# A change to a kernel

A Trainium2 kernel in raw Bass. Each change is traced through the code before it is run; then its result is given, and at the end why.

## The inputs

From the reference program:

~~~python
D_MODEL = 1024
BATCH = 1
SEQ = 512
DEPTH = 1
RET_HEADS = D_MODEL // 256
RET_QK_DIM = D_MODEL
RET_V_DIM = 2 * D_MODEL
RET_HEAD_QK = RET_QK_DIM // RET_HEADS
RET_HEAD_V = RET_V_DIM // RET_HEADS
RET_CHUNK = 128
ROPE_BASE = 10000.0
GN_EPS = 1e-5
CONV_DIM = D_MODEL
CONV_WIDTH = 31
LN_EPS = 1e-5
RMS_EPS = 1e-6
IN_SPLITS = (RET_QK_DIM, RET_QK_DIM, RET_V_DIM, RET_V_DIM, CONV_DIM, CONV_DIM, CONV_DIM, D_MODEL, D_MODEL)
IN_WIDTH = sum(IN_SPLITS)
MEM_LEN = 256
EPS = 1e-6
HEAD_DIM = 64
ATTN_WIDTH = D_MODEL // 2
ATTN_Q_HEADS = ATTN_WIDTH // HEAD_DIM
ATTN_KV_HEADS = 2
ATTN_REP = ATTN_Q_HEADS // ATTN_KV_HEADS
KV_WIDTH = ATTN_KV_HEADS * HEAD_DIM
WINDOW = 128
ATTN_BLOCK = 128
SGU_WIDTH = D_MODEL - ATTN_WIDTH
SGU_GROUP_DIM = 64
SGU_GROUPS = SGU_WIDTH // SGU_GROUP_DIM
SGU_CHUNK = 128
IN_WIDTH_2 = ATTN_WIDTH + 2 * KV_WIDTH + 2 * SGU_WIDTH
X_HEADS = 4
X_HEAD_DIM = D_MODEL // X_HEADS
N_GROUPS = 4
EXPERTS_PER_GROUP = 8
TOP_K = 2
MOE_BLOCK = 256
def setup_inputs(seed=0):
    out = dict(first_inputs(seed))
    for name, value in second_inputs(seed + 1).items():
        if name != "x":
            out[name + "_2"] = value
    return out
def setup_inputs(seed=0):
    import zlib
    import numpy as np
    out = dict(_drawn_inputs(seed))
    spreads = {}
    factors = {'conv_b': 4.25,
     'conv_ln_g': 4.19,
     'conv_ln_b': 8.0,
     'post_norm_g': 3.744,
     'q_norm_2': 2.953,
     'attn_sinks_2': 4.419,
     'sgu_norm_2': 4.14,
     'out_norm_sgu_2': 2.86,
     'norm_cross_2': 6.414,
     'norm_mem_2': 5.247,
     'cq_norm_2': 5.503,
     'ck_norm_2': 5.935,
     'norm_ffn_2': 8.0}
    for name, (base, spread) in spreads.items():
        noise = np.random.default_rng([zlib.crc32(name.encode()), seed]).standard_normal(out[name].shape)
        drawn = base * np.exp(spread * noise) if base else spread * noise
        out[name] = __import__('jax').numpy.asarray(drawn.astype(out[name].dtype))
    for name, factor in factors.items():
        out[name] = (out[name] * factor).astype(out[name].dtype)
    return out
~~~

## The kernel

This version passes the check below. Parts that the changes do not touch are left out, as marked.

~~~python
from contextlib import ExitStack
import concourse.bass as bass
import numpy as np
from concourse import mybir
P = 128
S = 512
D = 1024
MT = S // P
KT = D // P
HEADS, HQK, HV = 4, 256, 512
TAPS = 31
WIN_COLS = (1024, 1024, 2048, 2048, 1024, 1024, 1024, 1024, 1024)
OFF_Q, OFF_K, OFF_V, OFF_Z, OFF_UV, OFF_UG, OFF_ZC, OFF_GA, OFF_GB = [
    sum(WIN_COLS[:n]) for n in range(len(WIN_COLS))]
MEM, MM = 256, 2
AH, AD = 8, 64
XH, XD = 4, 256
GROUPS, PER_GROUP = 4, 8
# ... lines 19 to 32 left out
CONSTS = {}
# ... lines 34 to 67 left out
class Stage:
# ... lines 69 to 72 left out
    def place(self, k):
        return self.places[k]
    def before(self, k, i=0):
# ... lines 76 to 85 left out
        self.eng, self.sem, self.base, self.count = eng, sem, 0, 0
# ... lines 87 to 89 left out
    def wait(self, but=0):
        self.eng.wait_ge(self.sem, self.base + (self.count - but))
# ... lines 92 to 97 left out
def from_bank(first, uses):
    return [(first + k) % 8 for k in range(uses)]
# ... lines 100 to 103 left out
def head_banks(h):
    first, second = head_groups(h)
    ln = [("ln", (0, 3), 1)] if h == 0 else []
# ... lines 107 to 128 stand in the diff
CHUNK_PLAN = [
# ... lines 130 to 136 stand in the diff
def dense_pieces():
    first, chunk_of, ends = {}, [], {}
    def stage(name, per_chunk, last):
        first[name] = len(chunk_of)
        for j, n in enumerate(per_chunk):
            use = ("mix_rest", j - 3) if name == "mix" and j >= 3 else (name, j)
            chunk_of.extend((*use, k, k == n - 1) for k in range(n))
        ends.update({first[name] + p: fill for p, fill in last.items()})
    stage("conv", (2, 2, 1) * KT, {n: ("conv", n) for n in range(5 * KT)})
    stage("hq0", (4,), {3: ("hq0", 3)})
    for h in range(HEADS):
        more = h < HEADS - 1
        stage(f"head{h}", (4, 4, 4) if more else (4, 4),
              {3: (f"hv{h}", 3), 7: (f"hz{h}", 3)} | ({11: (f"hq{h + 1}", 3)} if more else {}))
# ... lines 151 to 156 stand in the diff
    return first, chunk_of, ends, used
PIECE, PIECE_CHUNK, PIECE_FILLS, PIECE_USES = dense_pieces()
# ... lines 159 to 163 left out
def build(nc, a, out):
    banks, chunks = stages(8, BANK_PLAN), stages(3, CHUNK_PLAN)
    ctx = ExitStack()
    with ctx:
        def sb(name, shape, dt=F32):
            return ctx.enter_context(nc.sbuf_tensor(name, shape, dt))
        def sem(name):
            return ctx.enter_context(nc.semaphore(name))
# ... lines 172 to 176 left out
        actT = act_parts[:, :].rearrange("p (h t n) -> p h t n", h=2, t=KT)
# ... lines 178 to 185 left out
        def cst(name, parts=P):
            lo, hi = CONSTS[name]
# ... lines 188 to 190 left out
        def carve(shape, at=None):
            n = int(np.prod(shape))
            lo = taken[0] if at is None else at
# ... lines 194 to 247 left out
        n_tok = carve([MT, D])
        sq_junk = carve([MT, 512])
        q_tok = carve([MT, 512])
        kv_tok = carve([MT, 256])
        u_tok = carve([MT, 512])
        g_tok = carve([MT, 512])
        attn_tok = carve([MT, 512])
# ... lines 255 to 260 left out
        sgu_junk = carve([512], at=2 * D + P + S + AD + AD + 512 + 8)
# ... lines 262 to 267 left out
        mem = carve([MM, D], at=0)
        memT = ring[:, 2, MM * D:MM * D + KT * MEM].rearrange("p (t n) -> p t n", t=KT)
        xv_tok = ring[:, 2, 0:MM * D].rearrange("p (m d) -> p m d", m=MM)
        xk_tok = carve([MM, D], at=MT * D + 7 * 1024)
        xkT = carve([KT, MEM], at=MT * D + 4 * D)
        taken[0] = MT * D + 10 * D
        cqn_row, ckn_row = carve([XD]), carve([XD])
        x_sq = carve([D])
        assert taken[0] <= ARENA - MT * D
        xq_tok = carve([MT, D], at=MT * D)
        xqT = carve([KT, S], at=0)
        xp_tok = carve([MT, XH, MEM], at=MT * D)
        xpT = carve([KT, S], at=MT * D + 6 * D)
# ... lines 281 to 327 left out
        ps = ctx.enter_context(nc.psum_tensor("ps", [P, 8, 512], F32))
        bank_filled = [sem(f"bank{b}_filled") for b in range(8)]
        bank_drained = [sem(f"bank{b}_drained") for b in range(8)]
        weights_landed = [sem(f"weights{s}_landed") for s in range(3)]
        weights_used = [sem(f"weights{s}_used") for s in range(3)]
# ... lines 333 to 351 left out
        ms_ready, rms_ready, x_ready = (sem(n) for n in ("ms_ready", "rms_ready", "x_ready"))
        x_rms_ready, in2_r_ready = sem("x_rms_ready"), sem("in2_r_ready")
        x_back, gains_in, x_tile_ready = sem("x_back"), sem("gains_in"), sem("x_tile_ready")
        row_ready, in2_ready, qk2_ready, qkT_ready = (sem(n) for n in (
            "rows_ready", "in2_ready", "qk2_ready", "qkT_ready"))
# ... lines 357 to 366 stand in the diff
        oh_ready, plan_col_ready, slot_oh_ready, plan_ready, slots_ready = (sem(n) for n in (
            "oh_ready", "plan_col_ready", "slot_oh_ready", "plan_ready", "slots_ready"))
# ... lines 369 to 383 left out
        st_ms, st_rms, st_r = mini(0, 32), mini(32, 32), mini(64, 32)
        bn6, mv, st_std = mini(96, 24), mini(120, 8), mini(128, 4)
        gn_r = mini(132, 4)
        mx, nmx, den = mini(136, 32), mini(168, 32), mini(200, 32)
# ... lines 388 to 396 left out
        mem_r = mini(478, MM)
# ... lines 398 to 400 left out
        in2_r = mini(508, MT)
        def tiles(w):
            return w.rearrange("(t p) n -> p t n", p=P)
# ... lines 404 to 419 left out
        def _(sp):
# ... lines 421 to 496 left out
            def project(stage, w, widths=None):
                at = 0
                for j, n in enumerate(widths or [512] * (w.shape[2] // 512)):
                    chunk(stage, j, lambda r: pair(r, w[:, :, at:at + n]))
                    at += n
            project("in2", tiles(a["w_in_2"]), (512, 256, 512, 512))
            sp.wait_ge(row_ready, MT)
            sp.dma_start(mem, a["mem_2"][0].rearrange("(m p) d -> p m d", p=P)).then_inc(mem_in, 16)
            sp.wait_ge(actT_ready, 6 * KT)
            for dst, v in ((qn_row, "q_norm_2"), (kn_row, "k_norm_2"), (sgun_row, "sgu_norm_2"), (sink_row, "attn_sinks_2")):
                sp.dma_start(dst, row(a[v]).partition_broadcast(P)).then_inc(gains_in, 16)
# ... lines 508 to 520 stand in the diff
                place, src = expert_place(j, odd), experts_w[j][bass.ds(expert, 1)].rearrange("o p n -> p (o n)")
                for n in range(2):
                    dst, half = place[:, n * 2048:(n + 1) * 2048], src[:, n * 2048:(n + 1) * 2048]
                    if used is not None:
                        sp.wait_ge(half_landed[2 * j + n], landed)
# ... lines 526 to 531 left out
                    sp.dma_start(dst, half).then_inc(half_landed[2 * j + n], 16)
            def ring_free(k):
                sp.wait_ge(weights_used[k], chunks["moe"].before(k))
# ... lines 535 to 539 left out
            sp.dma_start(wr[:, :, 0:GROUPS], tiles(a["w_router_group_2"])).then_inc(ffn_in, 16)
            for g in range(GROUPS):
                lo = 8 + g * PER_GROUP
                sp.dma_start(wr[:, :, lo:lo + PER_GROUP], tiles(a["w_router_expert_2"][g])).then_inc(ffn_in, 16)
# ... lines 544 to 553 left out
            sp.wait_ge(row_ready, 3 * MT)
            sp.dma_start(h3_rows.rearrange("(m p) d -> p m d", p=P), h3_tok).then_inc(h3_stored, 16)
            for m in range(MT):
                sp.wait_ge(bank_filled[banks["route"].place(m)], banks["route"].before(m) + 1)
# ... lines 558 to 581 left out
        def _(pe):
            def landed(stage, j, i=0):
                st = chunks[stage]
                pe.wait_ge(weights_landed[st.place(j)], (st.before(j, i) + 1) * 32)
                return ring[:, st.place(j), :]
            def bank(stage, k, i=0):
                st = banks[stage]
                n = st.before(k, i)
                if not (isinstance(n, int) and n == 0):
                    pe.wait_ge(bank_drained[st.place(k)], n)
                return ps[:, st.place(k), :]
            def filled(stage, k, last):
                last.then_inc(bank_filled[banks[stage].place(k)], 1)
# ... lines 595 to 598 left out
            def turn(stage, k, pieces, n=P, i=0):
                o = bank(stage, k, i)
                pe.nop().then_inc(settled, 1)
                for q, piece in enumerate(pieces):
                    rows = piece.shape[0]
                    f = int(np.prod(piece.shape[1:]))
                    mm = pe.transpose(o[0:f, q * n:q * n + rows], piece, ident[0:rows, 0:rows])
                filled(stage, k, mm)
            def project(stage, srcT, mtiles, widths, rows_wait=None):
                k = 0
                for j, n in enumerate(widths):
                    r = landed(stage, j)
                    w = r[:, 0:KT * n].rearrange("p (k n) -> p k n", k=KT)
                    for m in range(mtiles):
                        o = bank(stage, k)
                        mm = product(o[:, 0:n], [srcT[:, t, m * P:(m + 1) * P] for t in range(KT)],
                                     [w[:, t, :] for t in range(KT)])
                        mm.then_inc(bank_filled[banks[stage].place(k)], 1)
                        k += 1
            def split_product(o, lhs, rhs, start, stop):
                pe.matmul(o, lhs[1], rhs[0], start=start, stop=False)
                pe.matmul(o, lhs[0], rhs[1], start=False, stop=False)
                return pe.matmul(o, lhs[0], rhs[0], start=False, stop=stop)
            def hi_lo(v):
                return [v[:, h] for h in range(2)]
            def split(g):
                pe.wait_ge(dense_split, g + 1)
                return parts[:, g % 4]
            def piece_done(g, last):
                if g not in PIECE_FILLS:
                    last.then_inc(piece_used[g % 4], 1)
            def split_project(stage, widths, g, first_bank=0, ready=None, beside=None):
                k = first_bank
                for n in widths:
                    ks = 1024 // n
                    for q in range(KT // ks):
                        w = split(g).rearrange("p h (k n) -> p h k n", k=ks)
                        for m in range(MT):
                            o = bank(stage, k + m) if q == 0 else ps[:, banks[stage].place(k + m), :]
                            for c in range(ks):
                                t = q * ks + c
                                if ready is not None and k == first_bank and m == 0:
                                    pe.wait_ge(actT_ready, ready + t + 1)
                                mm = split_product(o[:, 0:n], hi_lo(actT[:, :, t, m * P:(m + 1) * P]),
                                                   hi_lo(w[:, :, c, :]), t == 0, t == KT - 1)
                            if q == KT // ks - 1:
                                filled(stage, k + m, mm)
                        piece_done(g, mm)
                        if beside is not None:
                            beside(q)
                        g += 1
                    k += MT
# ... lines 651 to 759 left out
            def turn_rows(stage, src, n):
                pe.wait_ge(row_ready, n * MT)
# ... lines 762 to 764 left out
            def scores(n):
# ... lines 766 to 773 left out
            def turn_qk(n):
# ... lines 775 to 778 left out
                if n == 1:
                    turn("qkT", 4, [kv_tok[:, m, 0:P] for m in range(MT)])
                    pe.wait_ge(mem_in, 16)
                for c in ((), (0, 1, 2), (3,), ())[n]:
                    turn("memT", c, [mem[:, m, (2 * c + q) * P:(2 * c + q + 1) * P] for q in range(2) for m in range(MM)])
            split_project("in2", (512, 256, 512), PIECE["in2"], ready=5 * KT)
            split_project("in2", (512,), PIECE["in2"] + 10, first_bank=3 * MT, beside=turn_qk)
            pe.wait_ge(qkT_ready, 5)
            scores(0)
# ... lines 788 to 802 stand in the diff
                o = bank("sgu", gp).rearrange("p (a c d) -> p a c d", a=2, c=MT)
                for c in range(2):
# ... lines 805 to 820 stand in the diff
                    pe.wait_ge(pT_ready, 4 * n + hd // 2 + 1)
                    halves = (0, 1) if n else (1,)
                    for w in halves:
                        mm = pe.matmul(o[:, hd * AD:(hd + 1) * AD], pT[:, 2 * hd + w, :],
# ... lines 825 to 831 stand in the diff
            for c in range(4):
                turn("xkT", c, [xk_tok[:, m, (2 * c + q) * P:(2 * c + q + 1) * P] for q in range(2) for m in range(MM)])
# ... lines 834 to 850 stand in the diff
                        hd = 2 * hp + c
# ... lines 852 to 864 stand in the diff
            pe.wait_ge(x_tile_ready, MT)
# ... lines 866 to 905 left out
            def up(stage, b, odd, i=0):
# ... lines 907 to 915 left out
                for n in range(2, 8):
# ... lines 917 to 920 left out
                    for c in range(2):
                        t = 2 * (n % 4) + c
                        half = slice(c * 512, (c + 1) * 512)
# ... lines 924 to 978 left out
        def _(act):
            own = Chain(act, act_own)
            def full(stage, k, i=0):
                st = banks[stage]
                act.wait_ge(bank_filled[st.place(k)], st.before(k, i) + 1)
                return ps[:, st.place(k), :]
            def drained(stage, k, ins):
                ins.then_inc(bank_drained[banks[stage].place(k)], 1)
            def release(stage, j):
                act.nop().then_inc(weights_used[chunks[stage].place(j)], 1)
            split_to = [0]
            def ahead(upto):
                for g in range(split_to[0], upto):
                    stage, j, k, _ = PIECE_CHUNK[g]
                    st = chunks[stage]
                    if k == 0:
                        act.wait_ge(weights_landed[st.place(j)], (st.before(j) + 1) * 32)
                    if g >= 4:
                        piece_released(act, g - 4)
                    act.copy(parts[:, g % 4, 0, :], ring[:, st.place(j), k * 1024:(k + 1) * 1024]).then_inc(dense_hi, 1)
                split_to[0] = max(upto, split_to[0])
            sets = [0]
            def roots(src, dst, eps_col, scale=1.0):
                sets[0] += 1
                act.wait_ge(ms_ready, sets[0])
                act.activation(dst, src, ACT.Sqrt, bias=eps[:, eps_col:eps_col + 1], scale=scale).then_inc(rms_ready, 1)
# ... lines 1005 to 1151 left out
            def take(stage, k, dst, func=ACT.Copy, done=None, n=512, mtiles=None, scale=None):
                o = full(stage, k)
                if mtiles and k % mtiles == mtiles - 1:
                    release(stage, k // mtiles)
                own(act.activation(dst, o[:, 0:n], func, **({} if scale is None else {"scale": scale})))
                own.wait()
                drained(stage, k, act.nop())
                if done is not None:
                    act.nop().then_inc(done, 1)
# ... lines 1161 to 1167 left out
            def x_squares(k):
                m = OUT_TILES[k]
                act.wait_ge(row_ready, k + 1)
                own(act.activation(squares, x[:, m, :], ACT.Square, accum_out=st_ms[:, MT + m:MT + m + 1]))
                own.wait()
                act.activation(st_rms[:, MT + m:MT + m + 1], st_ms[:, MT + m:MT + m + 1], ACT.Sqrt, bias=eps[:, 0:1],
                               scale=1.0 / D).then_inc(x_rms_ready, 1)
# ... lines 1175 to 1180 left out
            for k, m in enumerate(OUT_TILES):
                out_squares(MT + k, st_ms[:, m:m + 1])
                act.activation(st_rms[:, m:m + 1], st_ms[:, m:m + 1], ACT.Sqrt, bias=st_ms[:, 12 + m:13 + m],
                               scale=1.0 / D).then_inc(rms_ready, 1)
# ... lines 1185 to 1190 left out
            def take_turned():
                for r in range(4):
                    take("qkT", r, qT[:, r, :], done=qkT_ready)
                take("qkT", 4, kT[:, P:], done=qkT_ready)
                for c in range(4):
                    o = full("memT", c).rearrange("p (q n) -> p q n", q=2)
                    for q in range(2):
# ... lines 1198 to 1206 stand in the diff
                    ahead(PIECE["in2"] + in2_ahead[k])
                if k == 3 * MT:
                    take_turned()
                dst, n = ((q_tok, 512), (kv_tok, 256), (u_tok, 512), (g_tok, 512))[j]
                take("in2", k, dst[:, m, :], ACT.Gelu_apprx_tanh if j >= 2 else ACT.Copy, done=in2_ready, n=n,
                     scale=in2_r[:, m:m + 1])
# ... lines 1213 to 1235 stand in the diff
                    v = s_tok[n % 2][:, hd, :]
                    act.activation(v, v, ACT.Exp, bias=nmx[:, half + hd:half + hd + 1],
# ... lines 1238 to 1250 stand in the diff
            ahead(PIECE["xq"] + 2)
            for c in range(4):
                take("xkT", c, xkT[:, 2 * c:2 * c + 2, :].rearrange("p q n -> p (q n)"), done=xkT_ready)
            take_T("hqT", TAPS + 4)
# ... lines 1255 to 1287 stand in the diff
            def row_root(m):
                act.wait_ge(x_tile_ready, m + 1)
                own(act.activation(h3_tok[:, m, :], x[:, m, :], ACT.Square, accum_out=st_ms[:, m:m + 1]))
                own.wait()
                act.activation(st_rms[:, m:m + 1], st_ms[:, m:m + 1], ACT.Sqrt, bias=eps[:, 0:1], scale=1.0 / D).then_inc(rms_ready, 1)
# ... lines 1293 to 1301 left out
            def high(n, block, odd, used=None, ends=None):
# ... lines 1303 to 1308 left out
                act.copy(piece_parts(n)[:, 0, :], src[:, n % 4 * 1024:(n % 4 + 1) * 1024]).then_inc(piece_hi, 1)
# ... lines 1310 to 1320 left out
            def high_hidden(stage, i=0):
                o = full(stage, 3, i)
                act.copy(hidT[:, :, 0, :], o[:, 0:4 * SLOTS].rearrange("p (t n) -> p t n", t=4)).then_inc(hidT_hi, 1)
            def high_rows(stage, k, i=0):
                o = full(stage, k, i)
                act.copy(xg_rows, o[:, 0:KT // 2 * SLOTS].rearrange("p (t n) -> p t n", t=KT // 2)).then_inc(xg_rows_ready, 1)
                act.copy(xgT[:, :, 0, :], o.rearrange("p (t n) -> p t n", t=KT)).then_inc(xgT_hi, 1)
            def gate(stage, i=0):
                drained(stage, 1, act.activation(t_h[0:SLOTS, :], full(stage, 1, i)[0:SLOTS, :], ACT.Silu))
            def low_up(stage, i=0):
                act.copy(up_low[0:SLOTS, :], full(stage, 2, i)[SLOTS:2 * SLOTS, :]).then_inc(up_low_ready, 1)
# ... lines 1332 to 1370 left out
        def _(dve):
            own = Chain(dve, dve_own)
            def full(stage, k, i=0):
                st = banks[stage]
                dve.wait_ge(bank_filled[st.place(k)], st.before(k, i) + 1)
                return ps[:, st.place(k), :]
            def drained(stage, k, ins):
                ins.then_inc(bank_drained[banks[stage].place(k)], 1)
# ... lines 1379 to 1390 left out
            def reciprocals(lo, hi):
                sets[0] += 1
                dve.wait_ge(rms_ready, sets[0])
                own(dve.reciprocal(st_r[:, lo:hi], st_rms[:, lo:hi]))
                own.wait()
# ... lines 1396 to 1734 left out
            dve.nop().then_inc(vc_ready, 1)
            for c in range(2):
# ... lines 1737 to 1739 left out
                drained("sguw", c, dve.nop())
                dve.nop().then_inc(sguwT_ready, 1)
            def columns(v, n):
                lo = 16 * (n % 2)
# ... lines 1744 to 1763 left out
            for gp in range(4):
                o = full("sgu", gp).rearrange("p (a c d) -> p a c d", a=2, c=MT)
                for c in range(2):
                    g = 2 * gp + c
                    u = u_tok[:, :, g * AD:(g + 1) * AD]
                    own(dve.scalar_tensor_tensor(out=u, in0=o[:, c], scalar=sgub[:, g:g + 1], in1=u, op0=ALU.add, op1=ALU.mult))
                own.wait()
# ... lines 1771 to 1776 stand in the diff
                total, inv = columns(den, n)[0], columns(mx, n)[1]
                dve.wait_ge(sink_exp, n + 1)
                dve.wait_ge(p_ready, AH * (n + 1))
                own(dve.tensor_tensor(total, total, columns(nmx, n)[1], ALU.add))
                own.wait()
                own(dve.reciprocal(inv, total))
                for hp in range(4):
                    own(dve.tensor_copy(pT[:, 4 * hp:4 * hp + 4, :].rearrange("p a k -> p (a k)"), full(f"weights{n}", hp)))
# ... lines 1785 to 1805 stand in the diff
                    v = x[:, k % MT, (k // MT) * 512:(k // MT + 1) * 512]
# ... lines 1807 to 1810 left out
                    if tile_done is not None and k >= MT:
# ... lines 1812 to 1818 stand in the diff
            dve.nop().then_inc(ms_ready, 1)
            reciprocals(0, MM * XH)
            def scale_head(v, col, gain):
                own(dve.scalar_tensor_tensor(out=v, in0=v, scalar=st_r[:, col:col + 1], in1=gain, op0=ALU.mult, op1=ALU.mult))
# ... lines 1823 to 1826 left out
            dve.nop().then_inc(xk_ready, 1)
            add_out("out2", vc_ready)
            low_T("hqT", 8, TAPS + 4)
            mean_squares([x[:, m, :] for m in range(MT)], st_ms, x_sq)
            reciprocals(0, MT)
            own(dve.tensor_copy(in2_r, st_r[:, 0:MT]))
# ... lines 1833 to 1841 stand in the diff
                        own(dve.tensor_tensor_reduce(out=x_sq[:, k % 4 * XD:(k % 4 + 1) * XD], in0=v, in1=v, scale=1.0, scalar=0.0,
# ... lines 1843 to 1872 stand in the diff
            own(dve.memset(wr[:, :, GROUPS:8], 0.0))
            own.wait()
            own(dve.memset(no_group[:, GROUPS:8], -3.0e38))
            add_out("xout", x_tile_ready)
            dve.wait_ge(ffn_in, 16 * (2 + GROUPS))
            for m in range(MT):
# ... lines 1879 to 1884 left out
                dve.scalar_tensor_tensor(out=h3_tok[:, m, :], in0=x[:, m, :], scalar=st_r[:, m:m + 1], in1=ffn_row,
                                         op0=ALU.mult, op1=ALU.mult).then_inc(row_ready, 1)
# ... lines 1887 to 2018 left out
            moe = Chain(dve, dve_moe)
# ... lines 2020 to 2033 left out
                    moe(dve.tensor_tensor(y_blk[0:SLOTS, g * 512:(g + 1) * 512], full("moe", 4 + g, c)[0:SLOTS, :],
                                          y_low[0:SLOTS, g * 512:(g + 1) * 512], ALU.add))
# ... lines 2036 to 2039 left out
            def hidden(stage, b, i=0):
# ... lines 2041 to 2049 left out
                moe.wait()
# ... lines 2051 to 2088 left out
        def _(pool):
            own = Chain(pool, pool_own)
            split_to = [2]
            def lows(upto):
# ... lines 2093 to 2100 stand in the diff
                    if last:
                        pool.wait_ge(dense_split, g + 1)
                        pool.nop().then_inc(weights_used[st.place(j)], 1)
                split_to[0] = upto
# ... lines 2105 to 2117 left out
            for i in range(KT):
                lows(5 * i + 7)
                taps(i, 2, 5)
# ... lines 2121 to 2126 stand in the diff
            pairs = pool.snap(pool.value_load(n_pairs[0:1, 0:1], min_val=(EXPERTS - 1) // 2, max_val=(MAX_BLOCKS - 1) // 2))
            steps = pool.snap(pairs * 2 + 1)
# ... lines 2129 to 2145 left out
            def turned(stage, i=0):
                st = banks[stage]
                pool.wait_ge(bank_filled[st.place(0)], st.before(0, i))
# ... lines 2149 to 2181 left out
~~~

## The check

Each version is built for the chip and then run in the instruction-level simulator with its race detector on. The run must end, and the outputs must be finite and agree with the reference within bounds. A version can fail by a data race, a semaphore race, a deadlock, NaN or inf, wrong values, a read of memory that it has not written, or a refusal by the build. The simulator fills memory that was never written with NaN and refuses most reads of bytes that still belong to an earlier tile.

## Change 1, to the kernel above

~~~diff
--- before.py
+++ after.py
@@ -107,22 +107,20 @@
     qk = [(f"hq{h + 1}", first, 1)] if h < HEADS - 1 else []
     return [(f"hv{h}", first, 1), *ln, (f"hz{h}", second, 1), (f"hs{h}", first, 1), (f"ho{h}", second, 1), *qk,
             (f"ht{h}", second, 1)]
-MEMORY = (("xv", 0, 0), ("xv", 0, 1), ("xk", 0, 0), ("xk", 0, 1), ("xk", 1, 0), ("xk", 1, 1), ("xv_rest", 0, 0), ("xv_rest", 0, 1))
+MEMORY = (("xv", 0), ("xk", 0), ("xk", 1), ("xv_rest", 0))
 def attention_banks(n):
     more = n < MT - 1
-    return [*([(f"scores{n + 1}", (0, 1, 2, 3), 1)] if more else []), *([("mem1", (7,), 1)] if n == 0 else []),
-            (f"weights{n}", (4, 5, 6, 7), 1), *([(f"mem{n + 2}", (1,), 1)] if more else []), (f"attn{n + 1}", (0,), 1)]
+    return [*([(f"scores{n + 1}", (0, 1, 2, 3), 1)] if more else []), (f"weights{n}", (4, 5, 2, 3), 1), (f"attn{n + 1}", (4,), 1)]
 BANK_PLAN = [
     ("columns", 1, 1), ("hT", KT, 1), ("mod", (1,), 1), ("conv", [CONV_BANKS[(k + 1) % 6] for k in range(5 * KT)], 1), ("hq0", GROUP_A, 1),
     *[stage for h in range(HEADS) for stage in head_banks(h)],
     *[(f"mix{n}", GROUP_A + GROUP_B, 1) for n in range(2)], ("mix2", GROUP_A, 1), ("gate", GROUP_B[2:], 1), ("mix2b", GROUP_B, 1),
     ("out", GROUP_A + GROUP_B, 1),
-    ("h2T", KT, 1), ("in2", 16, 1), ("qkT", (0, 1, 2, 3, 0), 1), ("memT", (1, 2, 3, 0), 1), ("attn0", 4, 1), ("sguw", (6, 7), 1),
-    ("mem0", (5,), 1), ("sgu", (4, 6, 7, 5), 1), *[stage for n in range(MT) for stage in attention_banks(n)], ("mem5", (1,), 1),
+    ("h2T", KT, 1), ("in2", 16, 1), ("qkT", (0, 1, 2, 3, 0), 1), ("memT", (1, 2, 3, 0), 1), ("attn0", 4, 1), ("sguw", (4, 5), 1),
+    ("sgu", (4, 5, 2, 3), 1), *[(f"mem{j}", (6, 7), 1) for j in range(4)], *[stage for n in range(MT) for stage in attention_banks(n)],
     ("mixT", KT, 1), ("out2", 8, 1),
-    ("xkT", 4, 1), ("hqT", from_bank(4, KT), 1), ("xq", from_bank(5, 8), 1), ("xqT", (0, 1, 2, 3), 1),
-    ("mem6", (4,), 1), ("xqT_rest", (5, 6, 7, 0), 1),
-    ("xs", from_bank(1, 8), 1), ("mem7", (1,), 1), ("xpT", from_bank(2, 8), 1), ("xo", from_bank(1, 8), 1), ("xout", from_bank(2, 8), 1),
+    ("xkT", 4, 1), ("hqT", from_bank(4, KT), 1), ("xq", from_bank(5, 8), 1), ("xqT", (5, 6, 7, 0, 5, 6, 7, 0), 1),
+    ("xs", from_bank(1, 8), 1), ("xpT", from_bank(1, 8), 1), ("xo", from_bank(1, 8), 1), ("xout", from_bank(2, 8), 1),
     ("h3T", [4 + t % 4 for t in range(KT)], 1), ("route", 8, 1), ("moe0", (0,), 1), ("moe_first", 4, 1),
     ("moe", 6, 1),
 ]
@@ -130,7 +128,7 @@
     ("ada", 4, 1), ("conv", [(k + 1) % 3 for k in range(3 * KT)], 1), ("hq0", (1,), 1), *[(f"head{h}", (2, 0, 1), 1) for h in range(HEADS - 1)],
     (f"head{HEADS - 1}", (2, 0), 1),
     ("mix", (1, 2, 0), 1), ("gate", (1, 2), 1), ("mix_rest", (0, 1, 2), 1), ("out", 2, 1), ("in2", (2, 0, 1, 0), 1),
-    ("xv", (1,), 1), ("xk", (0, 1), 1), ("out2", (0, 1), 1), ("xq", (0, 1), 1), ("xv_rest", (0,), 1), ("xout", (1, 0), 1), ("moe", 3, 1),
+    ("xv", (1,), 1), ("xk", (0, 1), 1), ("xv_rest", (0,), 1), ("out2", (1, 0), 1), ("xq", (1, 0), 1), ("xout", (1, 0), 1), ("moe", 3, 1),
 ]
 def mix_use(n, k):
     return ("mix2b", k - 4) if n == 2 and k >= 4 else (f"mix{n}", k)
@@ -151,6 +149,9 @@
     stage("mix", (4,) * 6, {8 * n + 4 * j + 3: mix_use(n, 4 * j + 3) for n in range(3) for j in range(2)})
     stage("out", (4, 4), {3: ("out", 3), 7: ("out", 7)})
     stage("in2", (4, 2, 4, 4), {3: ("in2", 3), 5: ("in2", 7), 9: ("in2", 11), 13: ("in2", 15)})
+    stage("xv", (4,), {3: ("mem0", 1)})
+    stage("xk", (4, 4), {3: ("mem1", 1), 7: ("mem2", 1)})
+    stage("xv_rest", (4,), {3: ("mem3", 1)})
     for name in ("out2", "xq", "xout"):
         stage(name, (4, 4), {3: (name, 3), 7: (name, 7)})
     used = [sum(1 for p in range(g % 4, g + 1, 4) if p not in ends) for g in range(len(chunk_of))]
@@ -357,10 +358,10 @@
         smax_ready, p_ready, pT_ready = (sem(n) for n in ("smax_ready", "p_ready", "pT_ready"))
         sguw_in, sguwT_ready, vc_ready, actT_ready = (sem(n) for n in (
             "sguw_in", "sguwT_ready", "vc_ready", "actT_ready"))
-        mem_in, memT_ready, xkv_ready, xk_ready, xkT_ready = (sem(n) for n in (
-            "mem_in", "memT_ready", "xkv_ready", "xk_ready", "xkT_ready"))
-        xq_in, xq_ready, xqT_ready, xmax_ready, sink_exp, xp_ready, xpT_ready = (sem(n) for n in (
-            "xq_in", "xq_ready", "xqT_ready", "xmax_ready", "sink_exp", "xp_ready", "xpT_ready"))
+        mem_in, memT_hi, memT_ready, xkv_ready, xk_ready, xkT_ready = (sem(n) for n in (
+            "mem_in", "memT_hi_ready", "memT_ready", "xkv_ready", "xk_ready", "xkT_ready"))
+        xq_in, xqT_ready, xmax_ready, sink_exp, xexp_ready, xp_ready, xpT_ready = (sem(n) for n in (
+            "xq_in", "xqT_ready", "xmax_ready", "sink_exp", "xexp_ready", "xp_ready", "xpT_ready"))
         ffn_in, h3_stored, gate_in, gate_ready = (sem(n) for n in (
             "ffn_in", "h3_stored", "gate_in", "gate_ready"))
         h3T_even = sem("h3T_even_ready")
@@ -508,13 +509,13 @@
             sp.wait_ge(weights_used[2], chunks["moe"].before(2))
             sp.dma_start(sgu_w, a["sgu_w_2"].rearrange("g i j -> i g j")).then_inc(sguw_in, 16)
             project("xv", tiles(a["w_cv_2"])[:, :, 0:512])
-            for stage, w in (("xk", "w_ck_2"), ("out2", "w_out_2")):
-                project(stage, tiles(a[w]))
+            project("xk", tiles(a["w_ck_2"]))
+            project("xv_rest", tiles(a["w_cv_2"])[:, :, 512:])
+            project("out2", tiles(a["w_out_2"]))
             sp.wait_ge(actT_ready, 7 * KT)
             for dst, v in ((cqn_row, "cq_norm_2"), (ckn_row, "ck_norm_2")):
                 sp.dma_start(dst, row(a[v]).partition_broadcast(P)).then_inc(mem_in, 16)
             project("xq", tiles(a["w_cq_2"]))
-            project("xv_rest", tiles(a["w_cv_2"])[:, :, 512:])
             project("xout", tiles(a["w_co_2"]))
             experts_w = [a[n].rearrange("e (p t) f -> e p (t f)", p=P) for n in ("w1_2", "w3_2", "w2_2")]
             def expert_weights(j, expert, odd, landed=None, used=None):
@@ -788,15 +789,20 @@
             pe.wait_ge(sguw_in, 16)
             for c in range(2):
                 turn("sguw", c, [sgu_w[:, 4 * c + g, :] for g in range(4)])
-            def memory(u):
-                stage, j, m = MEMORY[u]
-                w = landed(stage, j).rearrange("p (k n) -> p k n", k=KT)
-                o = bank(f"mem{u}", 0)
-                for t in range(KT):
-                    pe.wait_ge(memT_ready, t + 1)
-                    mm = pe.matmul(o, memT[:, t, m * P:(m + 1) * P], w[:, t, :], start=t == 0, stop=t == KT - 1)
-                filled(f"mem{u}", 0, mm)
-            memory(0)
+            def memory(*pieces):
+                for u in pieces:
+                    j, q = u // 4, u % 4
+                    w = split(PIECE["xv"] + u).rearrange("p h (k n) -> p h k n", k=2)
+                    for m in range(MM):
+                        o = ps[:, banks[f"mem{j}"].place(m), :] if q else bank(f"mem{j}", m)
+                        for c in range(2):
+                            t = 2 * q + c
+                            pe.wait_ge(memT_ready, t + 1)
+                            mm = split_product(o, hi_lo(actT[:, :, t, m * P:(m + 1) * P]), hi_lo(w[:, :, c, :]), t == 0, t == KT - 1)
+                        if q == 3:
+                            filled(f"mem{j}", m, mm)
+                    piece_done(PIECE["xv"] + u, mm)
+            memory(0, 1, 2)
             pe.wait_ge(sguwT_ready, 2)
             pe.wait_ge(vc_ready, 1)
             for gp in range(4):
@@ -805,16 +811,16 @@
                     g = 2 * gp + c
                     mm = pe.matmul(o[:, c], sgu_wT[:, g, :], g_tok[:, :, g * AD:(g + 1) * AD], start=True, stop=True)
                 filled("sgu", gp, mm)
+            memory(3)
+            beside_scores, beside_weights = ((4, 5), (7,), (10, 11), ()), ((6,), (8, 9), (12,), (13,))
             for n in range(MT):
                 if n < MT - 1:
                     scores(n + 1)
-                if n == 0:
-                    memory(1)
+                memory(*beside_scores[n])
                 for hp in range(4):
                     pe.wait_ge(p_ready, AH * n + 2 * (hp + 1))
                     turn(f"weights{n}", hp, [s_tok[n % 2][:, 2 * hp + c, w * P:(w + 1) * P] for c in range(2) for w in range(2)])
-                if n < MT - 1:
-                    memory(n + 2)
+                memory(*beside_weights[n])
                 o = bank(f"attn{n + 1}", 0)
                 for hd in range(AH):
                     v = hd // 4
@@ -825,7 +831,7 @@
                                        kv_tok[:, n - 1 + w, P + v * AD:P + (v + 1) * AD],
                                        start=(w == halves[0]), stop=(w == 1))
                 filled(f"attn{n + 1}", 0, mm)
-            memory(5)
+            memory(14, 15)
             turn_rows("mixT", n_tok, 2)
             split_project("out2", (512, 512), PIECE["out2"], ready=6 * KT)
             pe.wait_ge(xk_ready, 1)
@@ -834,17 +840,11 @@
             pe.wait_ge(vc_ready, 1 + MT)
             for t in range(KT):
                 turn("hqT", t, [x[:, m, t * P:(t + 1) * P] for m in range(MT)])
-            split_project("xq", (512, 512), PIECE["xq"], ready=7 * KT)
-            for half, stage in enumerate(("xqT", "xqT_rest")):
-                pe.wait_ge(xq_ready, 1 + half)
-                for c in range(4):
-                    t = 4 * half + c
-                    turn(stage, c, [xq_tok[:, m, t * P:(t + 1) * P] for m in range(MT)])
-                if half == 0:
-                    memory(6)
-            pe.wait_ge(xkT_ready, 4)
-            pe.wait_ge(xqT_ready, KT)
-            for m in range(MT):
+            def turn_queries(half, m):
+                pe.wait_ge(xq_in, half * MT + m + 1)
+                turn("xqT", half * MT + m, [xq_tok[:, m, t * P:(t + 1) * P] for t in range(4 * half, 4 * half + 4)])
+            def memory_scores(m):
+                pe.wait_ge(xqT_ready, MT + m + 1)
                 for hp in range(2):
                     o = bank("xs", 2 * m + hp).rearrange("p (a k) -> p a k", a=2)
                     for c in range(2):
@@ -852,13 +852,24 @@
                         mm = product(o[:, c, :], [xqT[:, 2 * hd + q, m * P:(m + 1) * P] for q in range(2)],
                                      [xkT[:, 2 * hd + q, :] for q in range(2)])
                     filled("xs", 2 * m + hp, mm)
-            memory(7)
-            pe.wait_ge(xp_ready, MT * XH)
+            def turn_weights(m):
+                for hp in range(2):
+                    pe.wait_ge(xp_ready, m * XH + 2 * hp + 2)
+                    turn("xpT", 2 * m + hp, [xp_tok[:, m, 2 * hp + c, w * P:(w + 1) * P] for c in range(2) for w in range(2)])
+            split_project("xq", (512,), PIECE["xq"], ready=7 * KT)
+            split_project("xq", (512,), PIECE["xq"] + 4, first_bank=MT, beside=lambda q: turn_queries(0, q))
+            for m in range(MT):
+                turn_queries(1, m)
+            pe.wait_ge(xkT_ready, 4)
+            for m in range(MT):
+                memory_scores(m)
+                if m == MT - 2:
+                    turn_weights(0)
+            for m in range(1, MT):
+                turn_weights(m)
             pe.wait_ge(xkv_ready, 8)
-            for k in range(2 * XH):
-                turn("xpT", k, [xp_tok[:, m, k // 2, (k % 2) * P:(k % 2 + 1) * P] for m in range(MT)])
             for t in range(KT):
-                pe.wait_ge(xpT_ready, 2 * (t // 2 + 1))
+                pe.wait_ge(xpT_ready, 2 * MT - 1 + t // 4)
                 filled("xo", t, product(bank("xo", t), [xv_tok[:, w, t * P:(t + 1) * P] for w in range(MM)],
                                         [xpT[:, 2 * (t // 2) + w, :] for w in range(MM)]))
             split_project("xout", (512, 512), PIECE["xout"], ready=8 * KT)
@@ -1198,9 +1209,7 @@
                         own(act.activation(memT[:, 2 * c + q, :], o[:, q, :], ACT.Copy, scale=cols[:, 2 * c + q, TAPS + 5:TAPS + 6]))
                     own.wait()
                     drained("memT", c, act.nop())
-                    for q in range(2):
-                        act.nop().then_inc(memT_ready, 1)
-            in2_ahead = {0: 7, 4: 9, 8: 13, 12: 14}
+            in2_ahead = {0: 7, 4: 9, 8: 13, 12: 14, 13: 16, 14: 17}
             for k in range(16):
                 j, m = k // MT, k % MT
                 if k in in2_ahead:
@@ -1213,23 +1222,17 @@
                 if k in (MT - 1, 2 * MT - 1):
                     cnt_ = MT * (AH if k < MT else 2)
                     roots(st_ms[:, 0:cnt_], st_rms[:, 0:cnt_], 0, 1.0 / AD)
+            ahead(PIECE["xv"] + 4)
+            for t in range(0, KT, 2):
+                act.copy(actT[:, 0, t:t + 2, 0:MEM], memT[:, t:t + 2, :]).then_inc(memT_hi, 2)
             roots(st_ms[:, 0:MT + MM], st_rms[:, 0:MT + MM], 0, 1.0 / 512)
-            def memory(u):
-                stage, j, m = MEMORY[u]
-                half = 1 if stage == "xv_rest" else j
-                dst = (xk_tok if stage == "xk" else xv_tok)[:, m, half * 512:(half + 1) * 512]
-                o = full(f"mem{u}", 0)
-                if m == MM - 1:
-                    release(stage, j)
-                own(act.activation(dst, o, ACT.Copy, scale=mem_r[:, m:m + 1]))
-                own.wait()
-                drained(f"mem{u}", 0, act.nop())
-                act.nop().then_inc(xkv_ready, 1)
-            act.wait_ge(vc_ready, 1)
-            memory(0)
-            for n in range(MT):
-                if n == 1:
-                    memory(1)
+            def memory(j):
+                stage, half = MEMORY[j]
+                half = 1 if stage == "xv_rest" else half
+                for m in range(MM):
+                    dst = (xk_tok if stage == "xk" else xv_tok)[:, m, half * 512:(half + 1) * 512]
+                    take(f"mem{j}", m, dst, done=xkv_ready, scale=mem_r[:, m:m + 1])
+            def exps(n):
                 act.wait_ge(smax_ready, n + 1)
                 half = 16 * (n % 2)
                 for hd in range(AH):
@@ -1238,13 +1241,25 @@
                                    accum_out=den[:, half + hd:half + hd + 1]).then_inc(p_ready, 1)
                 sinkx = nmx[:, half + AH:half + 2 * AH]
                 act.activation(sinkx, sinkx, ACT.Exp).then_inc(sink_exp, 1)
-                if n == 0:
-                    roots(st_ms[:, MT:2 * MT], st_rms[:, MT:2 * MT], 0, 1.0 / 512)
-                else:
-                    memory(n + 1)
+            act.wait_ge(vc_ready, 1)
+            ahead(PIECE["xv"] + 7)
+            exps(0)
+            memory(0)
+            roots(st_ms[:, MT:2 * MT], st_rms[:, MT:2 * MT], 0, 1.0 / 512)
+            ahead(PIECE["xv"] + 9)
+            exps(1)
+            ahead(PIECE["xv"] + 11)
+            memory(1)
+            ahead(PIECE["xv"] + 12)
+            exps(2)
+            ahead(PIECE["xv"] + 15)
+            memory(2)
+            ahead(PIECE["xv"] + 16)
+            exps(3)
+            ahead(PIECE["out2"] + 2)
+            roots(st_ms[:, 0:MT], st_rms[:, 0:MT], 0, 1.0 / 512)
             ahead(PIECE["out2"] + 4)
-            roots(st_ms[:, 0:MT], st_rms[:, 0:MT], 0, 1.0 / 512)
-            memory(5)
+            memory(3)
             take_T("mixT", TAPS + 6)
             ahead(PIECE["out2"] + 8)
             roots(st_ms[:, 0:MM * XH], st_rms[:, 0:MM * XH], 0, 1.0 / XD)
@@ -1255,33 +1270,46 @@
             ahead(PIECE["xq"] + 4)
             roots(st_ms[:, 0:MT], st_rms[:, 0:MT], 0, 1.0 / D)
             act.wait_ge(in2_r_ready, 2)
-            for k in range(8):
-                if k % MT == 0:
-                    ahead(PIECE["xq"] + 7 + k)
-                take("xq", k, xq_tok[:, k % MT, (k // MT) * 512:(k // MT + 1) * 512], done=xq_in,
-                     scale=in2_r[:, k % MT:k % MT + 1])
-                if k % MT == MT - 1:
-                    lo = k // MT * 2 * MT
-                    roots(st_ms[:, lo:lo + 2 * MT], st_rms[:, lo:lo + 2 * MT], 0, 1.0 / XD)
-            for half, stage in enumerate(("xqT", "xqT_rest")):
-                for c in range(4):
-                    take(stage, c, xqT[:, 4 * half + c, :], done=xqT_ready)
-                if half == 0:
-                    memory(6)
-            for m in range(MT):
+            def take_queries(half):
+                ahead(PIECE["xq"] + 7 + MT * half)
+                for m in range(MT):
+                    take("xq", MT * half + m, xq_tok[:, m, half * 512:(half + 1) * 512], done=xq_in, scale=in2_r[:, m:m + 1])
+            def take_turned_queries(half):
+                for m in range(MT):
+                    o = full("xqT", MT * half + m).rearrange("p (t n) -> p t n", t=4)
+                    own(act.copy(xqT[:, 4 * half:4 * half + 4, m * P:(m + 1) * P], o))
+                    own.wait()
+                    drained("xqT", MT * half + m, act.nop())
+                    act.nop().then_inc(xqT_ready, 1)
+            def memory_exps(m):
                 for hp in range(2):
                     act.wait_ge(xmax_ready, 2 * m + hp + 1)
                     o = full("xs", 2 * m + hp).rearrange("p (a k) -> p a k", a=2)
                     for c in range(2):
                         hd = m * XH + 2 * hp + c
+                        r = 2 * MT * hp + 2 * m + c
                         own(act.activation(xp_tok[:, m, 2 * hp + c, :], o[:, c, :], ACT.Exp, bias=nmx[:, hd:hd + 1],
-                                           accum_out=den[:, hd:hd + 1]))
+                                           scale=st_r[:, r:r + 1], accum_out=den[:, hd:hd + 1]))
                     own.wait()
                     drained("xs", 2 * m + hp, act.nop())
-                act.nop().then_inc(xq_in, 1)
-            memory(7)
-            for k in range(8):
-                take("xpT", k, xpT[:, k, :], done=xpT_ready)
+                act.nop().then_inc(xexp_ready, 1)
+            def take_turned_weights(m):
+                for hp in range(2):
+                    o = full("xpT", 2 * m + hp).rearrange("p (k n) -> p k n", k=4)
+                    own(act.copy(xpT[:, 4 * hp:4 * hp + 4, m * P:(m + 1) * P], o))
+                    own.wait()
+                    drained("xpT", 2 * m + hp, act.nop())
+                    act.nop().then_inc(xpT_ready, 1)
+            for half in range(2):
+                take_queries(half)
+                take_turned_queries(half)
+            roots(st_ms[:, 0:4 * MT], st_rms[:, 0:4 * MT], 0, 1.0 / XD)
+            for m in range(MT):
+                memory_exps(m)
+                if m == MT - 2:
+                    take_turned_weights(0)
+            for m in range(1, MT):
+                take_turned_weights(m)
             take_T("xo", None)
             ahead(PIECE["xout"] + 8)
             own(act.activation(table_col, eps[:, 0:1], ACT.Sqrt))
@@ -1771,6 +1799,9 @@
                 drained("sgu", gp, dve.nop())
             mean_squares([u_tok[:, m, :] for m in range(MT)], st_ms[:, MT:2 * MT], sgu_junk)
             reciprocals(MT, 2 * MT)
+            def sgu_rows():
+                for m in range(MT):
+                    own(dve.tensor_scalar(n_tok[:, m, 512:], u_tok[:, m, :], st_r[:, MT + m:MT + m + 1], None, ALU.mult))
             for n in range(MT):
                 if n < MT - 1:
                     window_max(n + 1)
@@ -1785,21 +1816,20 @@
                     own.wait()
                     drained(f"weights{n}", hp, dve.nop())
                     dve.nop().then_inc(pT_ready, 1)
+                if n == MT - 1:
+                    sgu_rows()
                 o = full(f"attn{n + 1}", 0).rearrange("p (h d) -> p h d", d=AD)
                 own(dve.tensor_tensor(attn_tok[:, n, :].rearrange("p (h d) -> p h d", d=AD), o,
                                       inv.unsqueeze(2).to_broadcast([P, AH, AD]), ALU.mult))
                 own.wait()
                 drained(f"attn{n + 1}", 0, dve.nop())
-                own(dve.tensor_tensor_reduce(out=sgu_junk, in0=attn_tok[:, n, :], in1=attn_tok[:, n, :], scale=1.0, scalar=0.0,
+                own(dve.tensor_tensor_reduce(out=sgu_junk if n < MT - 1 else sq_junk[:, 0, :], in0=attn_tok[:, n, :], in1=attn_tok[:, n, :], scale=1.0, scalar=0.0,
                                              op0=ALU.mult, op1=ALU.add, accum_out=st_ms[:, n:n + 1]))
                 own.wait()
             dve.nop().then_inc(ms_ready, 1)
             reciprocals(0, MT)
             for m in range(MT):
-                own(dve.tensor_scalar(n_tok[:, m, 0:512], attn_tok[:, m, :], st_r[:, m:m + 1], None, ALU.mult))
-            own.wait()
-            for m in range(MT):
-                dve.tensor_scalar(n_tok[:, m, 512:], u_tok[:, m, :], st_r[:, MT + m:MT + m + 1], None, ALU.mult).then_inc(row_ready, 1)
+                dve.tensor_scalar(n_tok[:, m, 0:512], attn_tok[:, m, :], st_r[:, m:m + 1], None, ALU.mult).then_inc(row_ready, 1)
             low_T("mixT", 7, TAPS + 6)
             def add_out(stage, tile_done=None):
                 for k in range(8):
@@ -1812,7 +1842,7 @@
                         dve.nop().then_inc(tile_done, 1)
                 dve.nop().then_inc(x_ready, 1)
             dve.wait_ge(mem_in, 48)
-            own(dve.tensor_scalar(cqn_row, cqn_row, XD ** -0.5, None, ALU.mult))
+            own(dve.scalar_tensor_tensor(out=ckn_row, in0=cqn_row, scalar=XD ** -0.5, in1=ckn_row, op0=ALU.mult, op1=ALU.mult))
             dve.wait_ge(xkv_ready, 6)
             for m in range(MM):
                 head_squares(xk_tok[:, m, :], XH, XD, st_ms[:, XH * m:XH * (m + 1)], x_sq)
@@ -1833,9 +1863,9 @@
             own.wait()
             dve.nop().then_inc(in2_r_ready, 1)
             for half in range(2):
-                dve.wait_ge(xq_in, MT * (half + 1))
                 lo = half * 2 * MT
                 for m in range(MT):
+                    dve.wait_ge(xq_in, MT * half + m + 1)
                     for c in range(2):
                         v = xq_tok[:, m, (2 * half + c) * XD:(2 * half + c + 1) * XD]
                         k = 2 * m + c
@@ -1843,30 +1873,30 @@
                                                      op0=ALU.mult, op1=ALU.add, accum_out=st_ms[:, lo + k:lo + k + 1]))
                     if m % 2:
                         own.wait()
-                dve.nop().then_inc(ms_ready, 1)
-                reciprocals(lo, lo + 2 * MT)
-                for m in range(MT):
-                    for c in range(2):
-                        hd = 2 * half + c
-                        scale_head(xq_tok[:, m, hd * XD:(hd + 1) * XD], lo + 2 * m + c, cqn_row)
-                own.wait()
-                dve.nop().then_inc(xq_ready, 1)
-            for m in range(MT):
+            dve.nop().then_inc(ms_ready, 1)
+            reciprocals(0, 4 * MT)
+            def memory_max(m):
                 for hp in range(2):
-                    hd = m * XH + 2 * hp
+                    hd, r = m * XH + 2 * hp, 2 * MT * hp + 2 * m
                     o = full("xs", 2 * m + hp).rearrange("p (a k) -> p a k", a=2)
                     own(dve.tensor_reduce(mx[:, hd:hd + 2], o, AX.X, ALU.max))
                     own.wait()
-                    own(dve.tensor_scalar(nmx[:, hd:hd + 2], mx[:, hd:hd + 2], -1.0, None, ALU.mult))
+                    own(dve.scalar_tensor_tensor(out=nmx[:, hd:hd + 2], in0=mx[:, hd:hd + 2], scalar=-1.0, in1=st_r[:, r:r + 2],
+                                                 op0=ALU.mult, op1=ALU.mult))
                     own.wait()
                     dve.nop().then_inc(xmax_ready, 1)
-            for m in range(MT):
-                dve.wait_ge(xq_in, 8 + m + 1)
+            def memory_weights(m):
+                dve.wait_ge(xexp_ready, m + 1)
                 own(dve.reciprocal(mx[:, m * XH:(m + 1) * XH], den[:, m * XH:(m + 1) * XH]))
                 own.wait()
                 for hd in range(XH):
                     v = xp_tok[:, m, hd, :]
                     dve.tensor_scalar(v, v, mx[:, m * XH + hd:m * XH + hd + 1], None, ALU.mult).then_inc(xp_ready, 1)
+            for m in range(MT):
+                memory_max(m)
+                if m:
+                    memory_weights(m - 1)
+            memory_weights(MT - 1)
             low_T("xo", 9, None)
             full("xout", 0)
             own(dve.memset(no_group, 0.0))
@@ -2093,8 +2123,6 @@
                 for g in range(split_to[0], upto):
                     stage, j, k, last = PIECE_CHUNK[g]
                     st = chunks[stage]
-                    if g == PIECE["out2"]:
-                        pool.wait_ge(pT_ready, 4 * (MT - 1) + 1)
                     pool.wait_ge(dense_hi, g + 1)
                     pool.tensor_tensor(parts[:, g % 4, 1, :], ring[:, st.place(j), k * 1024:(k + 1) * 1024],
                                        parts[:, g % 4, 0, :].bitcast(F32), ALU.subtract).then_inc(dense_split, 1)
@@ -2121,6 +2149,13 @@
                 lows(5 * i + 8)
                 taps(i, 5, POOL_TAPS)
                 lows(5 * i + 9)
+            lows(PIECE["xv"] + 2)
+            for lo, hi in ((0, 2), (2, 4), (4, KT)):
+                pool.wait_ge(memT_hi, hi)
+                pool.tensor_tensor(actT[:, 1, lo:hi, 0:MEM], memT[:, lo:hi, :], actT[:, 0, lo:hi, 0:MEM].bitcast(F32),
+                                   ALU.subtract).then_inc(memT_ready, hi - lo)
+                if hi == 4:
+                    lows(PIECE["xv"] + 3)
             lows(len(PIECE_CHUNK))
             pool.wait_ge(h3_stored, 16)
             pool.wait_ge(plan_ready, 1)
~~~

### Trace

1. Hunks in order.
 - Plans: MEMORY becomes four halves. Memory projections move to banks 6,7; weights{n} uses 4,5,2,3; attn{n+1} uses 4; sguw uses 4,5; sgu uses 4,5,2,3. xqT becomes eight uses on 5,6,7,0,5,6,7,0, and xpT starts at bank 1.
 - Chunk plan: xv_rest moves before out2; out2 and xq become (1, 0).
 - dense_pieces: 16 new pieces (xv 4, xk 8, xv_rest 4).
 - Semaphores: adds memT_hi and xexp_ready, drops xq_ready.
 - SP: xv_rest is loaded before out2.
 - PE: memory() on split pieces through actT; turn_queries beside the second xq half; memory_scores and turn_weights.
 - Act: memT high halves into actT, exps/memory order, take_queries, take_turned_queries, memory_exps, take_turned_weights.
 - DVE: sgu_rows early, junk target at n=3, gains folded into ckn_row, q scaling folded into the exp, memory_max and memory_weights.
 - Pool: a wait on pT_ready is removed; memT low halves are added.

2. Piece arithmetic. A chunk is KT*512 = 4096 columns, so 4 pieces of 1024, each two k-tiles of 512. `w = split(PIECE["xv"] + u).rearrange("p h (k n) -> p h k n", k=2)` fits, with t = 2q + c covering 0..7. PE takes u in the order 0,1,2 | 3 | 4,5 | 6 | 7 | 8,9 | 10,11 | 12 | 13 | 14,15, which is monotone. Fills at xv+3, xk+3, xk+7 and xv_rest+3 name ("mem{j}", 1), the last `filled` of each j. The indices close.

3. memT through actT. Is actT still read by in2 when Act overwrites columns 0:MEM? The copies follow the loop over k = 0..15, and `take("in2", 15)` waits for the final in2 fill. The PSUM page of the Trainium skill states that matmuls start and complete in program order, so every in2 read is over. memT_hi reaches 2,4,6,8. Pool waits 2,4,8 and raises memT_ready by 2,2,4, giving 8. PE waits t+1. The next writer, `take_T("mixT", ...)`, follows memory(3) on Act, which waits for the last mem3 fill. Closed.

4. Pool start. `lows(PIECE["xv"] + 2)` needs dense_hi for xv+1. in2_ahead at k=13 gives in2+16, and in2 has 14 pieces, so this covers xv and xv+1. Those need in2+10 and in2+11 released, which the last in2 group does after its q=0 and q=1. `ahead(PIECE["xv"] + 4)` then needs in2+13, filled by k=15. No cycle.

5. Attention interleave. Act runs ahead(xv+7), exps(0), memory(0). xv+6 needs xv+2, consumed before sgu. mem0 fills at memory(3), after sgu, which waits on DVE work preceding the n loop. ahead(xv+9) needs xv+4, consumed after scores(1). ahead(xv+11) needs xv+6, consumed after weights0, whose p_ready of 8 came from exps(0). memory(1) needs xv+7, whose high half was made in ahead(xv+9). ahead(xv+15) needs xv+10, after scores(3). memory(2) needs xv+11, made in ahead(xv+12). ahead(out2+2) needs xv+13, after weights3, whose exps(3) is done. ahead(out2+4) needs xv+15, made in ahead(xv+16). Each demand points backward in Act's order. Closed.

6. Banks there. Bank 2 runs scores(0), sgu 2, scores1, weights0 hp 2; PE waits on the drained count before each. DVE runs window_max(n+1) before it takes weights{n}, so scores1 is drained first. Bank 4 runs weights0 hp 0, attn1, weights1 hp 0 in PE order. Closed.

7. DVE early rows. n_tok[:, m, 512:] may cover the carve of sgu_junk, whose offset 3336..3848 would meet row 3's 3584..4096 if n_tok starts at 0. The n=3 square goes to `sq_junk[:, 0, :]` instead. The start of n_tok and the carves of s_tok and pT are left out, but by that write DVE has waited for full weights3 and attn4, so their PE readers are over. `own.wait()` in n=3 completes sgu_rows before row_ready is raised. No failure shown.

8. Query phase, PE. The calls are `split_project("xq", (512,), PIECE["xq"], ready=7 * KT)` and then `split_project("xq", (512,), PIECE["xq"] + 4, first_bank=MT, beside=lambda q: turn_queries(0, q))`. With n=512, ks = 2 and q runs 0..3. Each q begins with `split(g)`, that is `pe.wait_ge(dense_split, g + 1)`, then the matmuls, then `piece_done`, and only then `beside(q)`. So:
 - q=0: piece xq+4, then turn_queries(0,0).
 - q=1: piece xq+5, then turn_queries(0,1).
 - q=2: piece xq+6, then turn_queries(0,2).
 - q=3: piece xq+7, then turn_queries(0,3).
 The fill of xqT use 3 therefore needs the split of piece xq+7.

9. Query phase, Act. The order is `ahead(PIECE["xq"] + 4)`, then for half 0 take_queries(0) and take_turned_queries(0), then half 1. take_queries(0) calls `ahead(PIECE["xq"] + 7 + MT * half)` = ahead(xq+7). Its loop is `range(split_to[0], upto)`, so the last high half made is xq+6. Is xq+7 made anywhere before xqT use 3 is awaited? take() and full() contain no ahead. take_turned_queries(0) contains only full, copy, wait and increments. The next ahead is in take_queries(1), ahead(xq+11), placed after take_turned_queries(0).

10. Following it. Act finishes xq takes 0..3, raising xq_in to 4, then copies xqT uses 0, 1 and 2. At m=3, `full("xqT", 3)` waits for bank 0's fill by turn_queries(0,3). PE at q=3 waits dense_split >= xq+8. Pool, inside `lows(len(PIECE_CHUNK))`, waits at `pool.wait_ge(dense_hi, g + 1)` with g = xq+7, so for xq+8. dense_hi stands at xq+7, and its next increment is Act's copy in ahead(xq+11), behind the wait Act is stuck on. The cycle is Act → PE → Pool → Act.

11. Could another route break it? xq has two chunks of 4 pieces, so xq+7 is the true last piece of the second half, and PE skips none. DVE supplies no dense_hi in the printed lines. The in2 counterpart shows the contrast: at k=12 Act calls ahead(in2+14), all 14 pieces, before take_turned(), so the turn_qk transposes could run. The old xq loop stepped from ahead(xq+7) to ahead(xq+11) with no transpose take between, so it did not need this. The suspicion holds.

12. Remaining places. The exp takes `scale=st_r[:, r:r + 1]` with r = 2*MT*hp + 2*m + c, matching DVE's lo + k. nmx is -max times a positive st_r, consistent with that scale. cqn and ckn gains are multiplied elementwise into k, which preserves the dot product. xs use 0 is bank 1, after xq use 4. turn_weights(0) comes after memory_scores(2), and Act takes it after memory_exps(2). memory_scores(3) needs banks 7 and 0, previously xqT, drained before the exps. Nothing here precedes the cycle.

13. Weighing. The memory interleave and its reuse of actT close. The query interleave stops on every schedule: Act needs the fourth query transpose before making the high half of xq+7, and PE needs that half before issuing the transpose. No earlier fault appears in the printed lines. The forecast is a deadlock in the xq phase.

Verdict before the run: it deadlocks (chance of passing: 3 in 100).

### Result

The version deadlocked.

~~~text
DeadlockException: Deadlock detected!
simulate(): machine quiescent with 50 timeline(s) still parked — deadlock:
  core 0 I-10743: parked on SemWait { wait: SyncWait { sync_type: semaphore, id: 191, ant_name: Some("xq_in"), wait_mode: sem_ge_imm, wait_value: Some(5), wait_reg: None }, receive_overhead_ns: 7 }
  core 0 I-12066: parked on SemWait { wait: SyncWait { sync_type: semaphore, id: 147, ant_name: Some("dense_hi_ready"), wait_mode: sem_ge_imm, wait_value: Some(166), wait_reg: None }, receive_overhead_ns: 35 }
  core 0 I-277: parked on SemWait { wait: SyncWait { sync_type: semaphore, id: 119, ant_name: Some("weights0_used"), wait_mode: sem_ge_imm, wait_value: Some(23), wait_reg: None }, receive_overhead_ns: 0 }
[cut]
~~~

## Trying a fix

Steps 8 to 10 hold. The wait for `dense_hi_ready` at 166 is Pool's `g + 1`: by the printed stages xq starts at piece 158, so g is xq+7 = 165. The wait for `xq_in` at 5 fits DVE at half 1, m 0. Act must make that high half before `take_turned_queries(0)`.

~~~diff
--- before.py
+++ after.py
@@ -1272,5 +1272,5 @@
             act.wait_ge(in2_r_ready, 2)
             def take_queries(half):
-                ahead(PIECE["xq"] + 7 + MT * half)
+                ahead(PIECE["xq"] + 8 + MT * half)
                 for m in range(MT):
                     take("xq", MT * half + m, xq_tok[:, m, half * 512:(half + 1) * 512], done=xq_in, scale=in2_r[:, m:m + 1])
~~~

Half 0 now makes xq+7 before any query transpose is awaited. It first waits for the release of xq+3, whose fill of xq use 3 needs no query take. Half 1 makes xout+3 after xq use 7 fills, which PE does before turn_queries(0,3), and its weights lie in the already needed first xout chunk. The exp and weight stages never ran, so a race or a wrong value hidden there, or in left-out carves, is the remaining risk. Chance of passing: 84 in 100.

The patched version passed the check.

The pass confirms that making xq+7 before the query transposes removes the deadlock; the patched version was not run on a chip. It cures the fault with a little extra order: Act starts take 0 only after xq+3 is released, giving up its overlap with PE's last fills of the first half. That release rests on the left-out `piece_released`. The try set the deadline too early: it is enough that xq+7 is made before Act waits in `full("xqT", 3)`, inside `take_turned_queries(0)`. The half 1 change is not part of this cure, since all of xq is already made by then, and it was not tested alone.

## Why change 1 failed

The deciding rule is in the code: an in-order engine must not wait for work that needs its own later instruction. Here three engines' semaphore waits form a cycle, so a chip would hang too (not run). Before the change, PE issued the query transposes only after both xq halves, and Act reached its second `ahead` at k=4 before it awaited any of them.

The trace in hindsight. Steps 8 to 10 decided it, and they hold. Step 6 rested on left-out lines for the draining of scores by `window_max`, and step 7 on the unseen start of `n_tok`. The wait for attn4 that step 7 cites holds for the square into `sq_junk[:, 0, :]` only: `sgu_rows()` writes `n_tok` before `full(f"attn{n + 1}", 0)`, so for those rows that wait gives no cover. The stop in the xq phase shows that the memory interleave of steps 2 to 6 ran without hanging; the patched version, which differs by one line, leaves no failure in steps 7 and 12 under this check.

To carry over. When transposes are interleaved as `beside` work in a split projection, check that the engine that awaits each transpose has already made every piece that PE consumes before issuing it, the last one included.
